# Four-layer transformer with differential, softmax, stick-breaking and forget-gate attention

A Trainium2 kernel in Tile, and a series of changes to it. Each change is traced through the code, then its result is given.

The kernel runs 256 tokens of width 1024 through four layers, each an attention block followed by an MLP or a convolutional gated FFN, in two token blocks of 128. Weights stream from HBM into `raw` tiles and are split into `float32r` high and low parts, and each projection sums three TensorE products. Activations are kept transposed in `yT` tiles of which two exist at a time, and head queries, keys and values sit in tiles tagged `q0`, `q1`, `k0`, `k1` and `vt`. The eight PSUM banks are divided by tag into two `acc`, two `ht`, two `sc`, one `pt` and one `po`. The scheduler derives all semaphores from tile accesses and gives a tile its slot at its first write, while `tc.issue_after` adds a few explicit issue-order edges.

## The inputs

The reference program's inputs, by name, type and shape:

~~~text
x: float32 [1, 256, 1024]
mem: float32 [1, 256, 1024]
a_norm_attn: float32 [1, 1024]
a_w_in: float32 [1, 1024, 2560]
a_lambda: float32 [1, 4, 64]
a_subln: float32 [1, 128]
a_mem_norm: float32 [1, 1024]
a_w_mem_kv: float32 [1, 1024, 512]
a_w_out: float32 [1, 1024, 1024]
a_norm_mlp: float32 [1, 1024]
a_w_up: float32 [1, 1024, 4096]
a_w_down: float32 [1, 4096, 1024]
kv_norm: float32 [1024]
w_kv: float32 [1024, 1536]
b_norm_attn: float32 [1, 1024]
b_w_in: float32 [1, 1024, 1024]
b_mem_norm: float32 [1, 1024]
b_w_mem_kv: float32 [1, 1024, 512]
b_w_out: float32 [1, 1024, 1024]
b_norm_mlp: float32 [1, 1024]
b_w_up: float32 [1, 1024, 4096]
b_w_down: float32 [1, 4096, 1024]
final_norm: float32 [1024]
sb_pre_g_2: float32 [1, 1024]
sb_w_qkv_2: float32 [1, 1024, 3072]
sb_w_o_2: float32 [1, 1024, 1024]
sb_post_g_2: float32 [1, 1024]
kv_norm_g_2: float32 [1024]
w_kvf_2: float32 [1024, 2064]
b_f_2: float32 [16]
fox_pre_g_2: float32 [1, 1024]
fox_w_q_2: float32 [1, 1024, 1024]
fox_w_o_2: float32 [1, 1024, 1024]
fox_post_g_2: float32 [1, 1024]
ffn_pre_g_2: float32 [2, 1024]
w_up_2: float32 [2, 1024, 5632]
conv_w_2: float32 [2, 3, 5632]
conv_b_2: float32 [2, 5632]
w_down_2: float32 [2, 2816, 1024]
ffn_post_g_2: float32 [2, 1024]
~~~

## The kernel

This version passes the check below.

~~~python
import math
from contextlib import ExitStack
import numpy as np
import concourse.bass as bass
import concourse.tile as tile
from concourse import mybir
F32 = mybir.dt.float32
F32R = mybir.dt.float32r
AF = mybir.ActivationFunctionType
ALU = mybir.AluOpType
PSUM = bass.MemoryType.PSUM
S, D, P = 256, 1024, 128
NT = S // P
KC = D // P
SELF_W = 768
F1 = 4 * D
F2 = ((8 * D // 3 + 127) // 128) * 128
H2 = 16
NEG = -1e30
EPS = 1e-6
LAM_INIT = 0.8 - 0.6 * math.exp(-0.3 * 0)
C_ID = 0
C_COS = C_ID + P
C_SIN = C_COS + 128
C_MASK = C_SIN + 128
C_STRICT = C_MASK + 256
C_TRI = C_STRICT + 256
C_ONE = C_TRI + P
C_N = C_ONE + 256
def const_table():
    c = np.zeros((P, C_N), np.float32)
    i = np.arange(P)
    c[:, C_ID:C_ID + P] = np.eye(P)
    half = 32
    inv = (1.0 / (np.float32(10000.0) ** (np.arange(half, dtype=np.float32) / half))).astype(np.float32)
    ang = np.arange(S, dtype=np.float32)[:, None] * inv[None, :]
    cos, sin = np.cos(ang).astype(np.float32), np.sin(ang).astype(np.float32)
    for t in range(NT):
        cc, ss = cos[t * P:(t + 1) * P], sin[t * P:(t + 1) * P]
        ct, st = np.concatenate([cc, cc], 1), np.concatenate([-ss, ss], 1)
        o = t * 64
        c[:, C_COS + o:C_COS + o + 64] = ct
        c[:, C_SIN + o:C_SIN + o + 64] = st
    c[:, C_MASK + P:C_MASK + 2 * P] = np.where(i[None, :] <= i[:, None], 0.0, NEG)
    c[:, C_STRICT + P:C_STRICT + 2 * P] = np.where(i[None, :] < i[:, None], 0.0, NEG)
    c[:, C_TRI:C_TRI + P] = np.where(i[:, None] <= i[None, :], 1.0, 0.0)
    c[:, C_ONE:C_ONE + 256] = 1.0
    return c
def body(ctx, tc, d, out):
    nc = tc.nc
    mm = nc.tensor.matmul
    act = nc.scalar.activation
    V = nc.vector
    cst = ctx.enter_context(tc.tile_pool(name="cst", bufs=1))
    wp = ctx.enter_context(tc.tile_pool(name="wp", bufs=1))
    ap_ = ctx.enter_context(tc.tile_pool(name="act", bufs=1))
    sm = ctx.enter_context(tc.tile_pool(name="sm", bufs=4))
    pp = ctx.enter_context(tc.tile_pool(name="pp", bufs=1, space=PSUM))
    O_BUFS = 2
    W_BUFS, RAW_BUFS, A_BUFS, T_BUFS, E_BUFS = 8, 3, 6, 3, 5
    nc.scalar.preload_act_table_set("natural_log_exp_and_others")
    def t512(name):
        return ap_.tile([P, 512], F32, name=name, tag="ev", bufs=E_BUFS)
    def a512(name, tag="at"):
        return ap_.tile([P, 512], F32, name=name, tag=tag, bufs=A_BUFS if tag == "at" else T_BUFS)
    def o256():
        return ap_.tile([P, 256], F32, name="on", tag="on", bufs=O_BUFS)
    def acc_tile(i=0):
        tag = ("acc", "pt", "po")[i]
        return pp.tile([P, 512], F32, name="acc", tag=tag, bufs=1 if i else 2)
    def tp_tile(tag="ht"):
        return pp.tile([P, 4, P], F32, name="tp", tag=tag, bufs=2 if tag == "ht" else 1)
    def sc_tile():
        return pp.tile([P, 512], F32, name="sc", tag="sc", bufs=2)
    def bc_row(ap1d, n):
        return bass.AP(tensor=ap1d.tensor, offset=ap1d.offset, ap=[[0, P], [1, n]])
    def gbc(ap1d):
        g = ap_.tile([P, D], F32, name="gb", tag="gb", bufs=1)
        with tc.issue_after(pows[3].ins):
            nc.gpsimd.dma_start(g, bc_row(ap1d, D))
        return g
    mem = ap_.tile([P, NT, D], F32, name="mem", tag="vt", bufs=1)
    x = cst.tile([P, NT, D], F32, name="x")
    con = cst.tile([P, C_N], F32, name="con")
    gr0, gr1 = t512("gr0"), t512("gr1")
    early = ["b_mem_norm", "a_norm_attn"]
    late = ["a_norm_mlp", "kv_norm", "b_norm_attn", "b_norm_mlp", "sb_pre_g_2", "kv_norm_g_2", "fox_pre_g_2",
            ("ffn_pre_g_2", 0), ("ffn_pre_g_2", 1)]
    def vec(n):
        if isinstance(n, tuple):
            return d[n[0]][n[1]]
        a = d[n]
        return a if len(a.shape) == 1 else a[0]
    def load_rows(dst, src, t):
        for c in range(2):
            cs = slice(c * 512, (c + 1) * 512)
            nc.sync.dma_start(dst[:, t, cs], src[0, t * P:(t + 1) * P, cs])
    load_rows(mem, d["mem"], 0)
    nc.scalar.dma_start(con[:, :P], d["con"][:, :P])
    nc.gpsimd.dma_start(gr0[:KC, :P], vec("a_mem_norm").rearrange("(c p) -> c p", p=P))
    ident = con[:, C_ID:C_ID + P]
    junk = cst.tile([P, 512], mybir.dt.bfloat16, name="junk")
    mhalf = cst.tile([P, 8], F32, name="mhalf")
    V.memset(mhalf, -0.5)
    gain = {}
    def to_columns(rows, n, dst):
        tp = tp_tile()
        nc.tensor.transpose(tp[:, 0, :n], rows[:n, :P], ident[:n, :n])
        V.tensor_copy(dst, tp[:, 0, :n])
    def gain_columns(rows, names, tag):
        g = cst.tile([P, len(names) * KC], F32, name=tag)
        to_columns(rows, len(names) * KC, g)
        for i, n in enumerate(names):
            gain[n] = g[:, i * KC:(i + 1) * KC]
    def load(kcs, segs):
        n = sum(s[2] for s in segs)
        r = wp.tile([P, 2048], F32, name="raw", tag="raw", bufs=RAW_BUFS)
        rv = r[:, :len(kcs) * n].rearrange("p (k n) -> p k n", n=n)
        o = 0
        for w, c0, m, _ in segs:
            wv = w.rearrange("(k p) n -> p k n", p=P)
            nc.sync.dma_start(rv[:, :, o:o + m], wv[:, kcs[0]:kcs[-1] + 1, c0:c0 + m])
            o += m
        return rv
    def split(rv, kcs, segs):
        K, n = rv.shape[1], rv.shape[2]
        per = 1 if n > 512 else 2
        res = []
        for k0 in range(0, K, per):
            k1 = min(K, k0 + per)
            hi = wp.tile([P, 1024], F32R, name="whi", tag="whi", bufs=W_BUFS)
            lo = wp.tile([P, 1024], F32R, name="wlo", tag="wlo", bufs=W_BUFS)
            hv = hi[:, :(k1 - k0) * n].rearrange("p (k n) -> p k n", n=n)
            lv = lo[:, :(k1 - k0) * n].rearrange("p (k n) -> p k n", n=n)
            if segs[0][3] is None:
                act(hv, rv[:, k0:k1], AF.Copy)
                V.tensor_tensor(lv, rv[:, k0:k1], hv.bitcast(F32), op=ALU.subtract)
            else:
                for k in range(k0, k1):
                    o = 0
                    for i, (_, _, m, g) in enumerate(segs):
                        if i + 1 < len(segs) and segs[i + 1][3] is g:
                            continue
                        e = sum(s[2] for s in segs[:i + 1])
                        gk = g[:, kcs[k]:kcs[k] + 1]
                        act(hv[:, k - k0, o:e], rv[:, k, o:e], AF.Copy, scale=gk)
                        V.scalar_tensor_tensor(lv[:, k - k0, o:e], rv[:, k, o:e], gk,
                                               hv[:, k - k0, o:e].bitcast(F32), op0=ALU.mult, op1=ALU.subtract)
                        o = e
            for k in range(k0, k1):
                res.append((hv[:, k - k0], lv[:, k - k0]))
        return res
    def weights(segs, between=None, after=()):
        pieces = [(0, 4), (4, 8)] if between is None else [(0, 2), (2, 4), (4, 8)]
        raw = []
        for a, b in pieces:
            kcs = list(range(a, b))
            raw.append((load(kcs, segs), kcs, segs))
            if between is not None and a == 0:
                between()
        with ExitStack() as order:
            for i in after:
                order.enter_context(tc.issue_after(i.ins))
            return [h for r in raw for h in split(*r)]
    def rows(w, k):
        segs = [(w, 0, D, None)]
        return split(load([k, k + 1], segs), [k, k + 1], segs)
    def mm3(acc, a, b, start, stop):
        mm(acc, lhsT=a[0], rhs=b[0], start=start, stop=False)
        mm(acc, lhsT=a[0], rhs=b[1], start=False, stop=False)
        mm(acc, lhsT=a[1], rhs=b[0], start=False, stop=stop)
    pows = []
    def power(ms, n):
        r = sm.tile([P, n], F32, name="rstd", bufs=6)
        pows.append(nc.gpsimd.tensor_tensor(r, ms, mhalf[:, :n], op=ALU.pow))
        return r
    def rstd_of(ss, n, width, scale):
        ms = sm.tile([P, n], F32, name="ms")
        q = scale ** -2
        V.tensor_scalar(ms, ss, q / width, q * EPS, op0=ALU.mult, op1=ALU.add)
        return power(ms, n)
    def row_rstd(lo, hi):
        ss = sm.tile([P, 2], F32, name="ss")
        for c, src in enumerate((lo, hi)):
            act(junk, src, AF.Square, accum_out=ss[:, c:c + 1])
        m0 = sm.tile([P, 1], F32, name="m0")
        V.tensor_scalar(m0, ss[:, 0:1], 1.0 / D, EPS, op0=ALU.mult, op1=ALU.add)
        ms = sm.tile([P, 1], F32, name="ms1")
        V.scalar_tensor_tensor(ms, ss[:, 1:2], 1.0 / D, m0, op0=ALU.mult, op1=ALU.add)
        return power(ms, 1)
    def x_rstd(t, src=None):
        src = x if src is None else src
        return row_rstd(src[:, t, :512], src[:, t, 512:])
    def yT_tiles():
        y = ap_.tile([P, KC, 2, S], F32R, name="yT", tag="yT", bufs=2)
        return y[:, :, 0], y[:, :, 1], y
    def to_T(dst, t, y, c0, g=None):
        n = y.shape[1] // P
        tp = tp_tile()
        for i in range(n):
            nc.tensor.transpose(tp[:, i, :], y[:, i * P:(i + 1) * P], ident)
        ts = slice(t * P, (t + 1) * P)
        if g is None:
            h, l = dst[0][:, c0:c0 + n, ts], dst[1][:, c0:c0 + n, ts]
            last = (act(h, tp[:, :n], AF.Copy),
                    V.tensor_tensor(l, tp[:, :n], h.bitcast(F32), op=ALU.subtract))
        else:
            for i in range(n):
                h, l = dst[0][:, c0 + i, ts], dst[1][:, c0 + i, ts]
                gk = g[:, c0 + i:c0 + i + 1]
                last = (act(h, tp[:, i], AF.Copy, scale=gk),
                        V.scalar_tensor_tensor(l, tp[:, i], gk, h.bitcast(F32), op0=ALU.mult, op1=ALU.subtract))
        return last
    def row_T(dst, t, xt, g=None, scale=None):
        for c in range(2):
            y = xt[:, c * 512:(c + 1) * 512]
            if scale is not None:
                ys = t512("y")
                V.tensor_scalar(ys, y, scale, None, op0=ALU.mult)
                y = ys
            last = to_T(dst, t, y, 4 * c, g)
        return last
    def tslice(yT, k, t):
        return (yT[0][:, k, t * P:(t + 1) * P], yT[1][:, k, t * P:(t + 1) * P])
    def mm_rows(acc, yT, t, ws):
        for k in range(KC):
            h = tslice(yT, k, t)[0]
            mm(acc, lhsT=h, rhs=ws[k][0], start=k == 0, stop=False)
            mm(acc, lhsT=h, rhs=ws[k][1], start=False, stop=False)
        for k in range(KC):
            mm(acc, lhsT=tslice(yT, k, t)[1], rhs=ws[k][0], start=False, stop=k == KC - 1)
    def proj(yT, segs, evac, ws=None):
        projs(yT, [(segs, evac)], None if ws is None else [ws])
    def projs(yT, parts, ws=None, after=()):
        if ws is None:
            ws = [weights(segs, after=after if i else ()) for i, (segs, _) in enumerate(parts)]
        for t in range(NT):
            for (segs, evac), w in zip(parts, ws):
                acc = acc_tile()[:, :sum(s[2] for s in segs)]
                mm_rows(acc, yT, t, w)
                evac(t, acc)
    def columns_T(acc, yT, ws, o):
        for k in range(KC):
            mm3(acc, tuple(h[:, o:o + P] for h in ws[k]), (yT[0][:, k, :], yT[1][:, k, :]), k == 0, k == KC - 1)
    def along_rows(rs):
        tp = tp_tile()
        for t in range(NT):
            nc.tensor.transpose(tp[:, t, :], rs[t].to_broadcast([P, P]), ident)
        R = cst.tile([P, S], F32, name="R", tag="R")
        V.tensor_copy(R, tp[:, :NT])
        return R
    def eighth(r):
        r8 = sm.tile([P, 1], F32, name="r8")
        V.tensor_scalar(r8, r, 0.125, None, op0=ALU.mult)
        return r8
    def rope(acc, t, r, dst):
        n = acc.shape[1]
        h = n // 64
        a = acc.rearrange("p (h s e) -> p h s e", s=2, e=32)
        cb, sb = C_COS + t * 64, C_SIN + t * 64
        cos = con[:, cb:cb + 64][:, None, :].to_broadcast([P, h, 64])
        t1, t2 = t512("rp1")[:, :n], t512("rp2")[:, :n]
        t2v = t2.rearrange("p (h s e) -> p h s e", s=2, e=32)
        V.scalar_tensor_tensor(t1.rearrange("p (h e) -> p h e", e=64), acc.rearrange("p (h e) -> p h e", e=64), r,
                               cos, op0=ALU.mult, op1=ALU.mult)
        for s in range(2):
            sn = con[:, sb + 32 * s:sb + 32 * s + 32][:, None, :].to_broadcast([P, h, 32])
            V.scalar_tensor_tensor(t2v[:, :, s], a[:, :, 1 - s], r, sn, op0=ALU.mult, op1=ALU.mult)
        V.tensor_tensor(dst, t1, t2, op=ALU.add)
    def heads_T(z, dst, t, p0):
        n = z.shape[1] // P
        tp = tp_tile()
        for i in range(n):
            nc.tensor.transpose(tp[:, i, :], z[:, i * P:(i + 1) * P], ident)
        act(dst[p0 // 4][:, p0 % 4:p0 % 4 + n, t * P:(t + 1) * P], tp[:, :n], AF.Copy)
    def scores(qs, ks, t, nk):
        n = len(qs[0])
        svs = [pairs(sc_tile(), nk, n) for _ in qs]
        for i in range(n):
            for sv, q, k in zip(svs, qs, ks):
                mm(sv[:, i], lhsT=q[i][:, t * P:(t + 1) * P], rhs=k[i][:, :nk], start=True, stop=True)
        return svs
    def row_scores(qT, kT, pr, t, nk, n=2):
        def heads(x):
            return [[x[pr // 4][c * 64:(c + 1) * 64, pr % 4 + j] for j in range(n)] for c in range(2)]
        return scores(heads(qT), heads(kT), t, nk)
    def pairs(tile_, nk, n=2):
        return tile_[:, :n * nk].rearrange("p (c k) -> p c k", c=n)
    def softmax_p(sv, causal, nk):
        n = sv.shape[1]
        p = pairs(a512("e"), nk, n)
        sums = sm.tile([P, n], F32, name="sums")
        nm = sm.tile([P, n], F32, name="nm")
        if causal:
            m = con[:, C_MASK + 256 - nk:C_MASK + 256]
            src = p
            for c in range(n):
                V.tensor_tensor_reduce(out=src[:, c], in0=sv[:, c], in1=m, scale=1.0, scalar=-3.0e38,
                                       op0=ALU.add, op1=ALU.max, accum_out=nm[:, c:c + 1])
        else:
            V.tensor_reduce(out=nm, in_=sv, op=ALU.max, axis=mybir.AxisListType.X)
            src = sv
        nn = sm.tile([P, n], F32, name="nn")
        V.tensor_scalar(nn, nm, -1.0, None, op0=ALU.mult)
        for c in range(n):
            act(p[:, c], src[:, c], AF.Exp, bias=nn[:, c:c + 1], accum_out=sums[:, c:c + 1])
        r = sm.tile([P, n], F32, name="rs")
        V.reciprocal(r, sums)
        return p, r
    def blocks_T(blocks):
        n = len(blocks)
        tp = tp_tile("pt")
        for i, b in enumerate(blocks):
            nc.tensor.transpose(tp[:, i, :], b, ident)
        pT = a512("pT", "pT")[:, :n * P].rearrange("p (n k) -> p n k", k=P)
        act(pT, tp[:, :n], AF.Copy)
        return pT
    def soft(sv, causal, nk):
        p, r = softmax_p(sv, causal, nk)
        for c in range(sv.shape[1]):
            V.tensor_scalar(p[:, c], p[:, c], r[:, c:c + 1], None, op0=ALU.mult)
        return p
    def weights_T(p, nk):
        return blocks_T([p[:, c, b * P:(b + 1) * P] for c in range(p.shape[1]) for b in range(nk // P)])
    def out_T(oT, t, o, c0):
        n = o.shape[1]
        h, l = (oT[i][:, c0:c0 + n, t * P:(t + 1) * P] for i in range(2))
        act(h, o, AF.Copy)
        V.tensor_tensor(l, o, h.bitcast(F32), op=ALU.subtract)
    def stick(sv, causal, nk):
        n = sv.shape[1]
        a, b = pairs(a512("ka"), nk, n), pairs(a512("kb"), nk, n)
        m = con[:, C_STRICT + 256 - nk:C_STRICT + 256][:, None, :].to_broadcast([P, n, nk])
        one = con[:, C_ONE:C_ONE + nk]
        V.tensor_tensor(a, sv, m, op=ALU.add)
        act(b, a, AF.Abs)
        act(b, b, AF.Exp, scale=-1.0)
        act(b, b, AF.Ln, bias=1.0)
        V.scalar_tensor_tensor(b, a, 0.0, b, op0=ALU.max, op1=ALU.add)
        for c in range(n):
            V.tensor_tensor_scan(out=b[:, c, ::-1], data0=one, data1=b[:, c, ::-1], initial=0.0,
                                 op0=ALU.mult, op1=ALU.add)
        V.tensor_tensor(a, a, b, op=ALU.subtract)
        act(a, a, AF.Exp)
        return a
    def quad(qT, kT, vcol, pr, t, causal, oT, c0, weigh=soft, n=2):
        nk = (t + 1) * P if causal else S
        nb = nk // P
        pTs = [weights_T(weigh(sv, causal, nk), nk) for sv in row_scores(qT, kT, pr, t, nk, n)]
        o = tp_tile("ht")
        for j in range(n):
            for b in range(nb):
                for c in range(2):
                    mm(o[c * 64:(c + 1) * 64, j], lhsT=vcol(b, 2 * (pr + j) + c), rhs=pTs[c][:, j * nb + b],
                       start=b == 0, stop=b == nb - 1)
        out_T(oT, t, o[:, :n], c0)
    def qk_tiles():
        return ([ap_.tile([P, 4, S], F32, name="qT", tag=f"q{i}", bufs=1) for i in range(2)],
                [ap_.tile([P, 4, S], F32, name="kT", tag=f"k{i}", bufs=1) for i in range(2)],
                ap_.tile([P, NT, D], F32, name="vt", tag="vt", bufs=1))
    def copy_to(dst, acc, scale):
        act(dst, acc, AF.Copy, scale=scale)
    class OutProj:
        def __init__(self, oT, w, order):
            self.oT, self.w, self.order, self.ws = oT, w, order, {}
        def run(self, t):
            a = [acc_tile(c + 1 if t else 0) for c in range(2)]
            todo = [(k, c) for k in self.order[:4] for c in range(2)] + [(k, c) for c in range(2) for k in self.order[4:]]
            for k, c in todo:
                if k not in self.ws:
                    k2 = k // 2 * 2
                    self.ws[k2], self.ws[k2 + 1] = rows(self.w, k2)
                b = tuple(h[:, c * 512:(c + 1) * 512] for h in self.ws[k])
                mm3(a[c], tslice(self.oT, k, t), b, k == self.order[0], k == self.order[-1])
            return a
    def add_residual(t, a, scale=None):
        for c in range(2):
            xs = x[:, t, c * 512:(c + 1) * 512]
            if scale is None:
                V.tensor_tensor(xs, a[c], xs, op=ALU.add)
            else:
                V.scalar_tensor_tensor(xs, a[c], scale, xs, op0=ALU.mult, op1=ALU.add)
    def add_post(t, a, g, then=None):
        r = row_rstd(a[0], a[1])
        ys = []
        for c in range(2):
            y = t512("py")
            V.tensor_tensor(y, a[c], g[:, c * 512:(c + 1) * 512], op=ALU.mult)
            ys.append(y)
        for c in range(2):
            xs = x[:, t, c * 512:(c + 1) * 512]
            V.scalar_tensor_tensor(xs, ys[c], r, xs, op0=ALU.mult, op1=ALU.add)
            if then is not None:
                then(t, c)
    n_u, last_gelu = [0], []
    def u_split(u):
        n_u[0] += 1
        hl = ap_.tile([P, 2, 512], F32R, name="u", tag=("q0", "q1", "k0", "k1")[n_u[0] % 4], bufs=1)
        hi, lo = hl[:, 0], hl[:, 1]
        act(hi, u, AF.Copy)
        V.tensor_tensor(lo, u, hi.bitcast(F32), op=ALU.subtract)
        return hi, lo
    def up_pair(yT, ws, o, j):
        s = t512("s")
        for i in range(2):
            b = sc_tile() if j == 0 else pp.tile([P, 512], F32, name="up", tag="ht", bufs=2)
            cs = slice(o + i * P, o + (i + 1) * P)
            for k in range(KC):
                mm(b, lhsT=ws[k][0][:, cs], rhs=yT[2][:, k].rearrange("p a s -> p (a s)"), start=k == 0, stop=False)
            for k in range(KC):
                mm(b[:, :S], lhsT=ws[k][1][:, cs], rhs=yT[0][:, k], start=False, stop=k == KC - 1)
            si = s[:, i * S:(i + 1) * S]
            act(si, b[:, S:], AF.Copy)
            V.tensor_tensor(si, b[:, :S], si, op=ALU.add)
        return s
    def up_tokens(yT, ws, f):
        pair = [None, None]
        for t in range(NT):
            acc = acc_tile()
            mm_rows(acc, yT, t, ws)
            ut = t512("ut")
            act(ut, acc, f)
            tp = tp_tile()
            for i in range(4):
                nc.tensor.transpose(tp[:, i, :], ut[:, i * P:(i + 1) * P], ident)
            for j in range(2):
                if t == 0:
                    pair[j] = t512("ur")
                pv = pair[j].rearrange("p (i s) -> p i s", s=S)
                act(pv[:, :, t * P:(t + 1) * P], tp[:, 2 * j:2 * j + 2], AF.Copy)
        return pair
    class Down:
        def __init__(self, w, n, finish, keep=3):
            self.w, self.n, self.finish, self.keep = w, n, finish, keep
            self.pend, self.accs = [], None
        def put(self, u, j):
            self.pend.append((u, j))
            if len(self.pend) > 1 and self.pend[0][1] < self.n - self.keep:
                self.go([self.pend.pop(0)])
        def go(self, items, last=False):
            if self.accs is None:
                self.accs = [[acc_tile(c + 1 if t else 0) for c in range(2)] for t in range(NT)]
            ws = [rows(self.w, 2 * j) for _, j in items]
            for t in range(NT):
                todo = [(u, j, wd, i, c) for (u, j), wd in zip(items, ws) for i in range(2) for c in range(2)]
                if last and t:
                    todo.sort(key=lambda e: e[4])
                for u, j, wd, i, c in todo:
                    o = i * S + t * P
                    a = (u[0][:, o:o + P], u[1][:, o:o + P])
                    b = tuple(h[:, c * 512:(c + 1) * 512] for h in wd[i])
                    mm3(self.accs[t][c], a, b, j == 0 and i == 0, j == self.n - 1 and i == 1)
                if last:
                    self.finish(t, self.accs[t])
        def end(self):
            self.go(self.pend, last=True)
    def mlp(yT, w_up, w_down, finish):
        dn = Down(w_down, F1 // 256, finish)
        for g in range(F1 // 512):
            ws = weights([(w_up, g * 512, 512, None)])
            rs = up_tokens(yT, ws, AF.Copy) if g == 0 else [None, None]
            for j in range(2):
                r = up_pair(yT, ws, j * 256, j) if rs[j] is None else rs[j]
                u = t512("u")
                V.scalar_tensor_tensor(u, r, 0.0, r, op0=ALU.max, op1=ALU.mult)
                dn.put(u_split(u), g * 2 + j)
        dn.end()
    def conv_ffn(yT, w_up, cw, cb, w_down, finish, chain):
        nch = F2 // P
        dn = Down(w_down, nch // 2, finish)
        for g in range(nch // 2):
            ws = weights([(w_up, g * 256, 256, None), (w_up, F2 + g * 256, 256, None)],
                         after=chain if g == 1 else ())
            hs = up_tokens(yT, ws, AF.Copy) if g == 0 else [None, None]
            cs = []
            for j in range(2):
                s = hs[j]
                if s is None:
                    s = up_pair(yT, ws, j * 256, j)
                h = t512("cv")
                for i in range(2):
                    ch = j * nch + 2 * g + i
                    hi, pi = h[:, i * S:(i + 1) * S], s[:, i * S:(i + 1) * S]
                    act(hi, pi, AF.Identity, scale=cw(2, ch), bias=cb(ch))
                    for tap, sh in ((1, 1), (0, 2)):
                        V.scalar_tensor_tensor(hi[:, sh:], pi[:, :S - sh], cw(tap, ch), hi[:, sh:],
                                               op0=ALU.mult, op1=ALU.add)
                cs.append(h)
            u = cs[0]
            last_gelu[:] = [act(u, u, AF.Gelu_apprx_tanh)]
            V.tensor_tensor(u, u, cs[1], op=ALU.mult)
            dn.put(u_split(u), g)
        dn.end()
    mkT, mv = {}, {}
    mT = yT_tiles()
    row_T(mT, 0, mem[:, 0])
    gain_columns(gr0, ["a_mem_norm"], "g_first")
    mr = []
    def kv_segs(l):
        return [(d[l + "_w_mem_kv"][0], 0, 512, gain[l + "_mem_norm"])]
    def mem_kv(l, ws=None):
        mkT[l] = [cst.tile([P, 2, S], F32, name="mkT" + l)]
        mv[l] = cst.tile([P, NT, 256], F32, name="mv" + l)
        def ev(t, acc):
            mk = t512("mk")
            copy_to(mk[:, :256], acc[:, :256], mr[t])
            copy_to(mv[l][:, t], acc[:, 256:], mr[t])
            heads_T(mk[:, :256], mkT[l], t, 0)
        proj(mT, kv_segs(l), ev, ws)
    def mem_attend(l, qmT, t, oT):
        quad(qmT, mkT[l], lambda b, h: mv[l][:, b, h * 64:(h + 1) * 64], 0, t, False, oT, 6)
    ws = weights(kv_segs("a"), lambda: load_rows(mem, d["mem"], 1))
    for i, n in enumerate(early):
        nc.sync.dma_start(gr1[i * KC:(i + 1) * KC, :P], vec(n).rearrange("(c p) -> c p", p=P))
    row_T(mT, 1, mem[:, 1])
    gain_columns(gr1, early, "g_early")
    mr += [x_rstd(t, mem) for t in range(NT)]
    mem_kv("a", ws)
    ws = weights(kv_segs("b"))
    for t in range(NT):
        load_rows(x, d["x"], t)
    nc.sync.dma_start(con[:, P:], d["con"][:, P:])
    xT = yT_tiles()
    for t in range(NT):
        row_T(xT, t, x[:, t], gain["a_norm_attn"])
    xr = [x_rstd(t) for t in range(NT)]
    mem_kv("b", ws)
    nch2 = 2 * F2 // P
    conv = [cst.tile([P, 4 * nch2], F32, name=f"conv{l}") for l in range(2)]
    small = ap_.tile([P, D], F32, name="small", tag="gb", bufs=1)
    gr2, lp = small[:, :P], small[:, P:P + 256]
    cr = small[:, 384:896].rearrange("p (l h e) -> p l h e", l=2, h=2)
    gsub = cst.tile([P, P], F32, name="gsub")
    with tc.issue_after(pows[-1].ins):
        nc.gpsimd.dma_start(lp, bc_row(d["a_lambda"], 256))
        nc.gpsimd.dma_start(gsub, bc_row(d["a_subln"], P))
        for i, n in enumerate(late):
            nc.gpsimd.dma_start(gr2[i * KC:(i + 1) * KC, :], vec(n).rearrange("(c p) -> c p", p=P))
        for l in range(2):
            for k in range(4):
                src = d["conv_w_2"][l, k] if k < 3 else d["conv_b_2"][l]
                nc.gpsimd.dma_start(cr[k % 2 * nch2:(k % 2 + 1) * nch2, l, k // 2],
                                    src.rearrange("(c p) -> c p", p=P))
    def tables():
        gain_columns(gr2, late, "g_late")
        for l in range(2):
            for h in range(2):
                to_columns(cr[:, l, h], 2 * nch2, conv[l][:, 2 * h * nch2:2 * (h + 1) * nch2])
    def layer_a(yT, rs):
        w = d["a_w_in"][0]
        qT, kT, v = qk_tiles()
        qmT = [cst.tile([P, 2, S], F32, name="qmT", tag="qmT")]
        oT = yT_tiles()
        r8 = [eighth(r) for r in rs]
        def turned(q):
            def f(t, acc):
                z = t512("z")
                rope(acc, t, r8[t] if q else rs[t], z)
                heads_T(z, qT if q else kT, t, 0)
            proj(yT, [(w, 0 if q else SELF_W, 512, None)], f)
        def qk_rest(t, acc):
            for q, dst, o in ((True, qT, 0), (False, kT, 256)):
                z = t512("z")[:, :256]
                rope(acc[:, o:o + 256], t, r8[t] if q else rs[t], z)
                heads_T(z, dst, t, 4)
        def v_first(t, acc):
            copy_to(v[:, t, 0:512], acc, rs[t])
        def v_qm(t, acc):
            copy_to(v[:, t, 512:768], acc[:, :256], rs[t])
            z = t512("z")[:, :256]
            V.tensor_scalar(z, acc[:, 256:], rs[t], 0.125, op0=ALU.mult, op1=ALU.mult)
            heads_T(z, qmT, t, 0)
        def diff(h, t, n=2):
            nk = (t + 1) * P
            nb = t + 1
            pr = [softmax_p(sv, True, nk) for sv in row_scores(qT, kT, h, t, nk, n)]
            nl = sm.tile([P, n], F32, name="nl")
            V.tensor_scalar(nl, pr[1][1], nlam, None, op0=ALU.mult)
            on = o256() if n == 2 else t512("on")
            wt = pr[0][0]
            for j in range(n):
                V.tensor_scalar(pr[1][0][:, j], pr[1][0][:, j], nl[:, j:j + 1], None, op0=ALU.mult)
                V.scalar_tensor_tensor(wt[:, j], pr[0][0][:, j], pr[0][1][:, j:j + 1], pr[1][0][:, j],
                                       op0=ALU.mult, op1=ALU.add)
            wT = blocks_T([wt[:, j, b * P:(b + 1) * P] for j in range(n) for b in range(nb)])
            o = tp_tile("po")
            for j in range(n):
                for b in range(nb):
                    mm(o[:, j], lhsT=wT[:, j * nb + b], rhs=v[:, b, (h + j) * P:(h + j + 1) * P],
                       start=b == 0, stop=b == nb - 1)
            ss = sm.tile([P, n], F32, name="ssd")
            for j in range(n):
                act(junk[:, :P], o[:, j], AF.Square, accum_out=ss[:, j:j + 1])
            rr = rstd_of(ss, n, P, 1.0 - LAM_INIT)
            for j in range(n):
                V.scalar_tensor_tensor(on[:, j * P:(j + 1) * P], o[:, j], rr[:, j:j + 1], gsub,
                                       op0=ALU.mult, op1=ALU.mult)
            to_T(oT, t, on, h)
        turned(False)
        turned(True)
        lpv = lp.rearrange("p (a e) -> p a e", e=64)
        lq = t512("lq")[:, :128].rearrange("p (a e) -> p a e", e=64)
        V.tensor_tensor(lq, lpv[:, 0:4:2], lpv[:, 1:4:2], op=ALU.mult)
        ls = sm.tile([P, 2], F32, name="ls")
        V.tensor_reduce(out=ls, in_=lq, op=ALU.add, axis=mybir.AxisListType.X)
        act(ls, ls, AF.Exp)
        nlam = cst.tile([P, 1], F32, name="nlam")
        V.scalar_tensor_tensor(nlam, ls[:, 1:2], -LAM_INIT, ls[:, 0:1], op0=ALU.add, op1=ALU.subtract)
        proj(yT, [(w, 2 * SELF_W, 512, None)], v_first)
        diff(0, 0, 4)
        proj(yT, [(w, 2 * SELF_W + 512, 256, None), (w, 3 * SELF_W, 256, None)], v_qm)
        diff(0, 1)
        tables()
        mem_attend("a", qmT, 0, oT)
        proj(yT, [(w, 4 * P, 256, None), (w, SELF_W + 4 * P, 256, None)], qk_rest)
        diff(2, 1)
        diff(4, 0)
        mem_attend("a", qmT, 1, oT)
        diff(4, 1)
        return OutProj(oT, d["a_w_out"][0], [0, 1, 2, 3, 6, 7, 4, 5])
    def layer_b(yT, rs, first):
        wkv, wq = d["w_kv"], d["b_w_in"][0]
        gk, gq = gain["kv_norm"], gain["b_norm_attn"]
        qT, kT, v = qk_tiles()
        qmT = [cst.tile([P, 2, S], F32, name="qmT", tag="qmT")]
        oT = yT_tiles()
        r8 = [eighth(r) for r in rs]
        def turned(q):
            def f(t, acc):
                z = t512("z")
                rope(acc, t, r8[t] if q else rs[t], z)
                heads_T(z, qT if q else kT, t, 0)
            proj(yT, [(wq, 0, 512, gq) if q else (wkv, 0, 512, gk)], f)
        def v_first(t, acc):
            copy_to(v[:, t, 0:512], acc, rs[t])
        def k_v(t, acc):
            copy_to(v[:, t, 512:768], acc[:, 256:], rs[t])
            z = t512("z")[:, :256]
            rope(acc[:, :256], t, rs[t], z)
            heads_T(z, kT, t, 4)
        def q_qm(t, acc):
            z = t512("z")
            rope(acc[:, :256], t, r8[t], z[:, :256])
            heads_T(z[:, :256], qT, t, 4)
            V.tensor_scalar(z[:, 256:], acc[:, 256:], rs[t], 0.125, op0=ALU.mult, op1=ALU.mult)
            heads_T(z[:, 256:], qmT, t, 0)
        def at(pr, t, n=2):
            quad(qT, kT, lambda b, h: v[:, b, h * 64:(h + 1) * 64], pr, t, True, oT, pr, n=n)
        turned(False)
        turned(True)
        proj(yT, [(wkv, SELF_W, 512, gk)], v_first)
        at(0, 0, 4)
        proj(yT, [(wq, 512, 256, gq), (wq, SELF_W, 256, gq)], q_qm)
        at(0, 1)
        mem_attend("b", qmT, 0, oT)
        proj(yT, [(wkv, 512, 256, gk), (wkv, SELF_W + 512, 256, gk)], k_v)
        at(2, 1)
        at(4, 0)
        mem_attend("b", qmT, 1, oT)
        at(4, 1)
        return OutProj(oT, d["b_w_out"][0], [0, 1, 2, 3, 6, 7, 4, 5])
    def layer_sb(yT, rs, first):
        w = d["sb_w_qkv_2"][0]
        qT, kT, v = qk_tiles()
        oT = yT_tiles()
        def qk(pr):
            ws = weights([(w, pr * P, 256, None), (w, D + pr * P, 256, None)])
            for i in range(2):
                acc = acc_tile()
                for j in range(2):
                    columns_T(acc[:, j * S:(j + 1) * S], yT, ws, (2 * j + i) * P)
                dst = (pr + i) // 4, (pr + i) % 4
                V.scalar_tensor_tensor(qT[dst[0]][:, dst[1]], acc[:, :S], 0.125, R, op0=ALU.mult, op1=ALU.mult)
                V.tensor_tensor(kT[dst[0]][:, dst[1]], acc[:, S:], R, op=ALU.mult)
        def vv(c):
            return ([(w, 2 * D + c * 512, 512, None)],
                    lambda t, acc: copy_to(v[:, t, c * 512:(c + 1) * 512], acc, rs[t]))
        def at(pr, t, n=2):
            quad(qT, kT, lambda b, h: v[:, b, h * 64:(h + 1) * 64], pr, t, True, oT, pr, stick, n)
        projs(yT, [vv(0), vv(1)], after=first)
        R = along_rows(rs)
        qk(0)
        qk(2)
        at(0, 0, 4)
        at(0, 1)
        qk(4)
        at(2, 1)
        qk(6)
        at(4, 0, 4)
        at(4, 1)
        at(6, 1)
        return OutProj(oT, d["sb_w_o_2"][0], list(range(KC)))
    def layer_fox(yT, rs, first):
        wkv, wq = d["w_kvf_2"], d["fox_w_q_2"][0]
        gk, gq = gain["kv_norm_g_2"], gain["fox_pre_g_2"]
        v = ap_.tile([P, NT, D], F32, name="vt", tag="vt", bufs=1)
        oT = yT_tiles()
        sums = tc.dram_tile([H2, 3, S], F32, name="sums")
        lf = cst.tile([P, NT, H2], F32, name="lf")
        bf = cst.tile([P, H2], F32, name="bf")
        with tc.issue_after(pows[3].ins):
            nc.gpsimd.dma_start(bf, bc_row(d["b_f_2"], H2))
        with tc.issue_after(last_gelu[0].ins):
            nc.scalar.preload_act_table_set("natural_log_exp_and_others")
        tri = con[:, C_TRI:C_TRI + P]
        one = con[:, C_ONE:C_ONE + P]
        lu = cst.tile([P, NT, H2], F32, name="lu")
        def v_f(t, acc):
            copy_to(v[:, t, D - 320:], acc[:, :320], rs[t])
            V.scalar_tensor_tensor(lu[:, t], acc[:, 320:], rs[t], bf, op0=ALU.mult, op1=ALU.add)
            if t == 0:
                return
            a = sm.tile([P, NT, H2], F32, name="fa", bufs=1)
            act(a, lu, AF.Abs)
            act(a, a, AF.Exp, scale=-1.0)
            act(a, a, AF.Ln, bias=1.0)
            V.scalar_tensor_tensor(lf, lu, 0.0, a, op0=ALU.min, op1=ALU.subtract)
            f = tp_tile()
            mm(f[:H2, 0], lhsT=lf[:, 0], rhs=tri, start=True, stop=True)
            mm(f[:H2, 1], lhsT=lf[:, 0], rhs=one, start=True, stop=False)
            mm(f[:H2, 1], lhsT=lf[:, 1], rhs=tri, start=False, stop=True)
            fr = ap_.tile([P, 4, S], F32, name="fr", tag="gb", bufs=1)
            act(fr[:H2, 0], f[:H2, :2], AF.Copy)
            act(fr[:H2, 2], f[:H2, :2], AF.Copy, scale=-1.0)
            V.memset(fr[:H2, 1], 1.0)
            nc.gpsimd.dma_start(sums, fr[:H2, :3])
        def vv(c0, n):
            return [(wkv, D + c0, n, gk)], lambda t, acc: copy_to(v[:, t, c0:c0 + n], acc, rs[t])
        aug = {}
        def qk(g):
            for q in (True, False):
                tag = "q" if q else "k"
                aug[g, q] = ap_.tile([P, 4, S], F32, name="aug", tag=tag + str(g % 2), bufs=1)
                row = 0 if q else 1
                nc.gpsimd.dma_start(aug[g, q][64:66], sums[g * 4:(g + 1) * 4, row:row + 2].rearrange("h r s -> r h s"))
            ws = weights([(wkv, g * 256, 256, gk), (wq, g * 256, 256, gq)])
            for i in range(2):
                acc = acc_tile()
                for j in range(2):
                    columns_T(acc[:, j * S:(j + 1) * S], yT, ws, (2 * j + i) * P)
                for c in range(2):
                    r = slice(c * 64, (c + 1) * 64)
                    V.tensor_tensor(aug[g, False][:64, 2 * i + c], acc[r, :S], R[r], op=ALU.mult)
                    V.scalar_tensor_tensor(aug[g, True][:64, 2 * i + c], acc[r, S:], 0.125, R[r],
                                           op0=ALU.mult, op1=ALU.mult)
        def at(g, t):
            nk = (t + 1) * P
            nb = t + 1
            o = tp_tile("ht")
            n = 2 if t else 4
            for h0 in range(0, 4, n):
                sv, = scores([[aug[g, True][:66, h0 + c] for c in range(n)]],
                             [[aug[g, False][:66, h0 + c] for c in range(n)]], t, nk)
                pT = weights_T(soft(sv, True, nk), nk)
                for j in range(0, n, 2):
                    for b in range(nb):
                        for c in range(2):
                            h = 4 * g + h0 + j + c
                            mm(o[c * 64:(c + 1) * 64, (h0 + j) // 2], lhsT=v[:, b, h * 64:(h + 1) * 64],
                               rhs=pT[:, (j + c) * nb + b], start=b == 0, stop=b == nb - 1)
            out_T(oT, t, o[:, :2], 2 * g)
        projs(yT, [([(wkv, 2 * D - 320, 320 + H2, gk)], v_f)])
        R = along_rows(rs)
        projs(yT, [vv(0, 384)])
        qk(0)
        qk(1)
        at(0, 0)
        at(0, 1)
        projs(yT, [vv(384, 320)])
        at(1, 0)
        qk(2)
        at(2, 0)
        at(1, 1)
        qk(3)
        at(3, 0)
        at(2, 1)
        at(3, 1)
        return OutProj(oT, d["fox_w_o_2"][0], list(range(KC)))
    def before_mlp(op, g):
        yT, r2 = yT_tiles(), []
        for t in range(NT):
            add_residual(t, op.run(t))
            row_T(yT, t, x[:, t], g)
            r = x_rstd(t)
            s = sm.tile([P, 1], F32, name="r2", bufs=4)
            V.tensor_tensor(s, r, r, op=ALU.mult)
            r2.append(s)
        return yT, r2
    def run_mlp(l, op):
        yT, r2 = before_mlp(op, gain[l + "_norm_mlp"])
        nxt = {}
        def finish(t, a):
            if t == 0:
                nxt["yT"], nxt["r"] = yT_tiles(), []
            add_residual(t, a, r2[t])
            if l == "b":
                if t == 0:
                    nxt["g"] = gbc(d["final_norm"])
                r = x_rstd(t)
                V.scalar_tensor_tensor(x[:, t], x[:, t], r, nxt["g"], op0=ALU.mult, op1=ALU.mult)
            last = row_T(nxt["yT"], t, x[:, t], gain["sb_pre_g_2"] if l == "b" else None)
            nxt.setdefault("last", last)
            nxt["r"].append(x_rstd(t))
        mlp(yT, d[l + "_w_up"][0], d[l + "_w_down"][0], finish)
        return nxt["yT"], nxt["r"], nxt["last"]
    def run_ffn(l, op, g_post):
        yT = yT_tiles()
        g = gbc(g_post)
        for t in range(NT):
            add_post(t, op.run(t), g)
            last = row_T(yT, t, x[:, t], gain["ffn_pre_g_2", l], x_rstd(t))
        g2 = gbc(d["ffn_post_g_2"][l])
        nxt = {}
        def store(t, c):
            nc.sync.dma_start(out[0, t * P:(t + 1) * P, c * 512:(c + 1) * 512], x[:, t, c * 512:(c + 1) * 512])
        def finish(t, a):
            add_post(t, a, g2, store if l else None)
            if l == 0:
                if t == 0:
                    nxt["yT"], nxt["r"] = yT_tiles(), []
                last = row_T(nxt["yT"], t, x[:, t])
                nxt.setdefault("last", last)
                nxt["r"].append(x_rstd(t))
        nn = 2 * F2 // P
        ct = conv[l]
        conv_ffn(yT, d["w_up_2"][l], lambda tap, ch: ct[:, tap * nn + ch:tap * nn + ch + 1],
                 lambda ch: ct[:, 3 * nn + ch:3 * nn + ch + 1], d["w_down_2"][l], finish, last)
        return nxt.get("yT"), nxt.get("r"), nxt.get("last")
    st = run_mlp("a", layer_a(xT, xr))
    st = run_mlp("b", layer_b(*st))
    st = run_ffn(0, layer_sb(*st), d["sb_post_g_2"][0])
    run_ffn(1, layer_fox(*st), d["fox_post_g_2"][0])
_INS = ["x", "mem", "a_norm_attn", "a_w_in", "a_lambda", "a_subln", "a_mem_norm", "a_w_mem_kv", "a_w_out",
        "a_norm_mlp", "a_w_up", "a_w_down", "kv_norm", "w_kv", "b_norm_attn", "b_w_in", "b_mem_norm",
        "b_w_mem_kv", "b_w_out", "b_norm_mlp", "b_w_up", "b_w_down", "final_norm", "sb_pre_g_2", "sb_w_qkv_2",
        "sb_w_o_2", "sb_post_g_2", "kv_norm_g_2", "w_kvf_2", "b_f_2", "fox_pre_g_2", "fox_w_q_2", "fox_w_o_2",
        "fox_post_g_2", "ffn_pre_g_2", "w_up_2", "conv_w_2", "conv_b_2", "w_down_2", "ffn_post_g_2"]
def kernel(**inputs):
    import concourse.bacc as bacc
    from concourse.bass_utils import run_bass_kernel_spmd
    nc = bacc.Bacc("TRN2", target_bir_lowering=False, num_devices=1)
    arrays, d = {}, {}
    for name in _INS:
        a = np.ascontiguousarray(inputs[name])
        arrays["in_" + name] = a
        d[name] = nc.dram_tensor("in_" + name, a.shape, mybir.dt.from_np(a.dtype), kind="ExternalInput").ap()
    con = const_table()
    arrays["in_con"] = con
    d["con"] = nc.dram_tensor("in_con", con.shape, F32, kind="ExternalInput").ap()
    out = nc.dram_tensor("out_h", (1, S, D), F32, kind="ExternalOutput").ap()
    with tile.TileContext(nc) as tc:
        with ExitStack() as ctx:
            body(ctx, tc, d, out)
    r = run_bass_kernel_spmd(nc, [arrays], core_ids=[0])
    return r.results[0]["out_h"]
~~~

## The check

Each version is built for the chip and then run in the instruction-level simulator with its race detector on. The run must end, and the outputs must be finite and agree with the reference within bounds. A version can fail by a data race (a PSUM bank conflict among them), a semaphore race, a deadlock, NaN or inf, wrong values, a read of memory that it has not written, or a refusal by the build. The simulator fills memory that was never written with NaN and refuses most reads of bytes that still belong to an earlier tile. Tile gives a tile its slot at its first write; tiles of one tag take their slots in the order in which the code first writes them, while other ready work may be reordered; a deadlock over slots is found when the kernel is built.

## Change 1, to the kernel above

~~~diff
--- before.py
+++ after.py
@@ -249,6 +249,11 @@
         R = cst.tile([P, S], F32, name="R", tag="R")
         V.tensor_copy(R, tp[:, :NT])
         return R
+    def together(calls):
+        first = calls[0]()
+        with tc.issue_after(first.ins), tc.high_priority():
+            for c in calls[1:]:
+                c()
     def eighth(r):
         r8 = sm.tile([P, 1], F32, name="r8")
         V.tensor_scalar(r8, r, 0.125, None, op0=ALU.mult)
@@ -270,15 +275,14 @@
     def heads_T(z, dst, t, p0):
         n = z.shape[1] // P
         tp = tp_tile()
-        for i in range(n):
-            nc.tensor.transpose(tp[:, i, :], z[:, i * P:(i + 1) * P], ident)
+        together([lambda i=i: nc.tensor.transpose(tp[:, i, :], z[:, i * P:(i + 1) * P], ident) for i in range(n)])
         act(dst[p0 // 4][:, p0 % 4:p0 % 4 + n, t * P:(t + 1) * P], tp[:, :n], AF.Copy)
     def scores(qs, ks, t, nk):
         n = len(qs[0])
         svs = [pairs(sc_tile(), nk, n) for _ in qs]
-        for i in range(n):
-            for sv, q, k in zip(svs, qs, ks):
-                mm(sv[:, i], lhsT=q[i][:, t * P:(t + 1) * P], rhs=k[i][:, :nk], start=True, stop=True)
+        together([lambda i=i, sv=sv, q=q[i], k=k[i]: mm(sv[:, i], lhsT=q[:, t * P:(t + 1) * P], rhs=k[:, :nk],
+                                                   start=True, stop=True)
+                  for i in range(n) for sv, q, k in reversed(list(zip(svs, qs, ks)))])
         return svs
     def row_scores(qT, kT, pr, t, nk, n=2):
         def heads(x):
@@ -310,8 +314,8 @@
     def blocks_T(blocks):
         n = len(blocks)
         tp = tp_tile("pt")
-        for i, b in enumerate(blocks):
-            nc.tensor.transpose(tp[:, i, :], b, ident)
+        together([lambda i=i, b=b: nc.tensor.transpose(tp[:, i, :], b, ident)
+                  for i, b in reversed(list(enumerate(blocks)))])
         pT = a512("pT", "pT")[:, :n * P].rearrange("p (n k) -> p n k", k=P)
         act(pT, tp[:, :n], AF.Copy)
         return pT
~~~

The change adds a helper `together`, which issues a group's remaining TensorE calls after its first at high priority, and uses it in `heads_T`, `scores` and `blocks_T`, the latter two in reversed order. Two things are to be checked: whether the two `sc` tiles still get and free their slots when the second is written first, and whether each lambda keeps its own column and operands.

`sc_tile` declares `tag="sc", bufs=2`, and one call of `scores` opens two tiles for `row_scores` or one in `layer_fox`. With `reversed(list(zip(svs, qs, ks)))` the first write goes to `svs[1]` and the second to `svs[0]`, so they take slots in that order. The earlier holders of those slots are read by Vector and Scalar instructions of earlier code, in `softmax_p`, `stick` or `up_pair`, and these need nothing from this group. `tc.issue_after(first.ins)` adds only edges from the first call to later ones. Two tiles meet two slots, every edge points forward, and no circle forms.

The defaults `i=i, sv=sv, q=q[i], k=k[i]` are evaluated as each lambda is made. With `n` = 4 and two tiles that gives 8 calls, each tile's columns 0 to 3 once, each `start=True, stop=True`, so nothing accumulates between calls. `heads_T` binds `i=i`; `blocks_T` binds `i=i, b=b`, so reversal keeps block `b` with `tp[:, i, :]`. The free names `t`, `nk`, `z` and `tp` stay fixed until `together` returns. Every column is written from its own operands.

Verdict: it passes the check.

Result: the version passed the check.

## Change 2, on top of change 1

~~~diff
--- before.py
+++ after.py
@@ -280,7 +280,7 @@
     def scores(qs, ks, t, nk):
         n = len(qs[0])
         svs = [pairs(sc_tile(), nk, n) for _ in qs]
-        together([lambda i=i, sv=sv, q=q[i], k=k[i]: mm(sv[:, i], lhsT=q[:, t * P:(t + 1) * P], rhs=k[:, :nk],
+        together([lambda sv=sv, q=q[i], k=k[i]: mm(sv[:, i], lhsT=q[:, t * P:(t + 1) * P], rhs=k[:, :nk],
                                                    start=True, stop=True)
                   for i in range(n) for sv, q, k in reversed(list(zip(svs, qs, ks)))])
         return svs
@@ -352,11 +352,9 @@
         nb = nk // P
         pTs = [weights_T(weigh(sv, causal, nk), nk) for sv in row_scores(qT, kT, pr, t, nk, n)]
         o = tp_tile("ht")
-        for j in range(n):
-            for b in range(nb):
-                for c in range(2):
-                    mm(o[c * 64:(c + 1) * 64, j], lhsT=vcol(b, 2 * (pr + j) + c), rhs=pTs[c][:, j * nb + b],
-                       start=b == 0, stop=b == nb - 1)
+        together([lambda j=j, b=b, c=c: mm(o[c * 64:(c + 1) * 64, j], lhsT=vcol(b, 2 * (pr + j) + c),
+                                           rhs=pTs[c][:, j * nb + b], start=b == 0, stop=b == nb - 1)
+                  for j in range(n) for b in range(nb) for c in (1, 0)])
         out_T(oT, t, o[:, :n], c0)
     def qk_tiles():
         return ([ap_.tile([P, 4, S], F32, name="qT", tag=f"q{i}", bufs=1) for i in range(2)],
~~~

The change removes the `i=i` default from the lambdas in `scores` and issues the value matmuls of `quad` through `together`, with `c` taken as 1, then 0. Two things are to be checked: whether `start=True` on one half of `o` leaves the other half's partial sums intact, and whether each call in `scores` writes its own column `sv[:, i]`.

In `quad`, `c` = 1 writes partitions 64 to 127 of `o` and `c` = 0 writes 0 to 63. The Trainium skill's page "PSUM — Partial Sum Buffer" says that a first matmul clears written-bits over its bank and the 32-partition quadrants it writes, and no data. A start for `c` = 1 thus touches quadrants 2 and 3 only. Both groups of one `j` stop before the next `j` starts, so the partial sums survive and this place holds.

In `scores` the lambda's defaults are now `sv=sv, q=q[i], k=k[i]`, while its body still says `sv[:, i]`. That `i` is the comprehension's variable, and `together` runs after the list is complete, when `i` is `n - 1`. The first use is `diff(0, 0, 4)`, with `nk` = 128. All eight calls write `sv[:, 3]`, four per tile, and PSUM columns 0 to 383 get no writer. These are the first two tiles of tag `sc`, so nothing earlier filled them. `softmax_p` begins at `c` = 0 with `in0=sv[:, c]` and reads columns 0 to 127, which were never written.

Verdict: it reads memory that it has not written, or goes out of bounds.

Result: the version read memory that it had not written, or went out of bounds.

~~~text
RuntimeError: Attempt to read data for psum tensor sc_713 (id: 29) accessed memory that's uninitialized
~~~

## Change 3, to the kernel above

~~~diff
--- before.py
+++ after.py
@@ -353,7 +353,7 @@
                 for c in range(2):
                     mm(o[c * 64:(c + 1) * 64, j], lhsT=vcol(b, 2 * (pr + j) + c), rhs=pTs[c][:, j * nb + b],
                        start=b == 0, stop=b == nb - 1)
-        out_T(oT, t, o[:, :n], c0)
+        out_T(oT, t, o[:, :2], c0)
     def qk_tiles():
         return ([ap_.tile([P, 4, S], F32, name="qT", tag=f"q{i}", bufs=1) for i in range(2)],
                 [ap_.tile([P, 4, S], F32, name="kT", tag=f"k{i}", bufs=1) for i in range(2)],
@@ -406,9 +406,13 @@
             b = sc_tile() if j == 0 else pp.tile([P, 512], F32, name="up", tag="ht", bufs=2)
             cs = slice(o + i * P, o + (i + 1) * P)
             for k in range(KC):
-                mm(b, lhsT=ws[k][0][:, cs], rhs=yT[2][:, k].rearrange("p a s -> p (a s)"), start=k == 0, stop=False)
-            for k in range(KC):
-                mm(b[:, :S], lhsT=ws[k][1][:, cs], rhs=yT[0][:, k], start=False, stop=k == KC - 1)
+                both = lambda: mm(b, lhsT=ws[k][0][:, cs], rhs=yT[2][:, k].rearrange("p a s -> p (a s)"),
+                                  start=k == 0, stop=k == KC - 1)
+                if k == 0:
+                    both()
+                mm(b[:, :S], lhsT=ws[k][1][:, cs], rhs=yT[0][:, k], start=False, stop=False)
+                if k:
+                    both()
             si = s[:, i * S:(i + 1) * S]
             act(si, b[:, S:], AF.Copy)
             V.tensor_tensor(si, b[:, :S], si, op=ALU.add)
~~~

The change passes `o[:, :2]` to `out_T` in `quad` and interleaves the two matmul series of `up_pair` over `k`, using a lambda `both`. Two things are to be checked: whether `b` is started once and receives every product before its last matmul, and whether `out_T` copies every pair that `quad` computes into `oT` for each `n` in use.

For `k` = 0, `both()` runs first with `start=True` over all 512 columns of `b`, followed by the low-part matmul on `b[:, :S]`. For `k` = 1 to 7 the low-part matmul comes first and `both()` follows with `start=False`; `stop` is set at `k` = 7. The lambda is called in the iteration that makes it, so its `k` is current. That is 8 + 8 matmuls, one start, and the last one closes the whole of `b`. This place holds.

`out_T` takes `n = o.shape[1]`, which `o[:, :2]` fixes at 2. The first `quad` with `n` = 4 is `at(0, 0, 4)` in `layer_b`: it computes pairs 0 to 3 for `t` = 0 but copies only columns 0 and 1. The other calls for `t` = 0 fill 6, 7 (`mem_attend`) and 4, 5 (`at(4, 0)`); `at(2, 1)` fills 2, 3 for `t` = 1 only. `op.run(0)` reaches `k` = 2 and reads `tslice(self.oT, k, t)`. This `oT` is the sixth tile of tag `yT` on two slots, so those bytes still belong to an earlier `yT` tile.

Verdict: it reads memory that it has not written, or goes out of bounds.

Result: the version read memory that it had not written, or went out of bounds.

~~~text
RuntimeError: Attempt to read data for sbuf tensor yT_3044 (id: 515) accessed memory that's potentially conflicting with
  - yT_1364 (line 195, 
~~~
